# Finer-grained hi/lo weight splitting across the FFN loop and its hand-over to the next phase, with reordered attention output mixing

A Trainium2 kernel in raw Bass, reviewed for correctness before it was run.

## The reference

~~~python
import math
import jax, jax.numpy as jnp
from jax import lax
import numpy as np
D_MODEL = 1024
BATCH = 1
SEQ = 256
DEPTH = 2
CHUNK = 64
N_PREV_CHUNKS = 8
BAND = CHUNK * (N_PREV_CHUNKS + 1)
MAX_REL = 128
HEAD_DIM = 64
MIX_WIDTH = D_MODEL
D_SB = MIX_WIDTH // 2
D_CA = MIX_WIDTH - D_SB
H_SB = D_SB // HEAD_DIM
H_CA = D_CA // HEAD_DIM
SB_QBLOCK = 128
D_FF = int(round(8 * D_MODEL / 3 / 256)) * 256
FFN_RESIDUAL = 0.5
ALPHA = (2 * DEPTH) ** 0.25
BETA_INIT = (8 * DEPTH) ** -0.25
LN_EPS = 1e-5
RMS_EPS = 1e-6
kernel_name = "hybrid_stickbreak_chunkattn_macaron_deepnorm"
def layer_norm(x, g, b):
    xf = x.astype(jnp.float32)
    mu = jnp.mean(xf, axis=-1, keepdims=True)
    xc = xf - mu
    var = jnp.mean(xc * xc, axis=-1, keepdims=True)
    y = xc * lax.rsqrt(var + LN_EPS) * g.astype(jnp.float32) + b.astype(jnp.float32)
    return y.astype(x.dtype)
def swiglu(x, w_gate, w_up, w_down):
    return (jax.nn.silu(x @ w_gate) * (x @ w_up)) @ w_down
def head_rmsnorm(o, g):
    of = o.astype(jnp.float32)
    of = of * lax.rsqrt(jnp.mean(of * of, axis=-1, keepdims=True) + RMS_EPS)
    b, s, h, d = o.shape
    return (of.reshape(b, s, h * d) * g.astype(jnp.float32)).astype(o.dtype)
def stick_breaking_attention(q, k, v):
    seq = q.shape[2]
    scale = 1.0 / math.sqrt(q.shape[-1])
    outs = []
    for i in range(seq // SB_QBLOCK):
        q0 = i * SB_QBLOCK
        q1 = q0 + SB_QBLOCK
        qi = q[:, :, q0:q1]
        kp = k[:, :, :q1]
        vp = v[:, :, :q1]
        z = jnp.einsum('bhqd,bhkd->bhqk', qi, kp).astype(jnp.float32) * scale
        t_pos = q0 + jnp.arange(SB_QBLOCK)[:, None]
        s_pos = jnp.arange(q1)[None, :]
        causal = s_pos < t_pos
        log_keep = jnp.where(causal, jax.nn.log_sigmoid(-z), 0.0)
        log_surv = lax.cumsum(log_keep, axis=3, reverse=True) - log_keep
        w = jnp.where(causal, jnp.exp(jax.nn.log_sigmoid(z) + log_surv), 0.0)
        outs.append(jnp.einsum('bhqk,bhkd->bhqd', w.astype(v.dtype), vp))
    return jnp.concatenate(outs, axis=2)
def chunked_rel_attention(q, k, v, rel_bias):
    b, seq, h, d = q.shape
    n_chunks = seq // CHUNK
    pad = N_PREV_CHUNKS * CHUNK
    scale = 1.0 / math.sqrt(d)
    k_pad = jnp.pad(k, ((0, 0), (pad, 0), (0, 0), (0, 0)))
    v_pad = jnp.pad(v, ((0, 0), (pad, 0), (0, 0), (0, 0)))
    qi = jnp.arange(CHUNK)[:, None]
    kj = jnp.arange(BAND)[None, :]
    rel = qi + pad - kj
    bias = rel_bias[:, jnp.clip(rel, -MAX_REL, MAX_REL) + MAX_REL].astype(jnp.float32)
    neg = jnp.finfo(jnp.float32).min
    def one_chunk(c):
        start = c * CHUNK
        qc = lax.dynamic_slice_in_dim(q, start, CHUNK, axis=1)
        kc = lax.dynamic_slice_in_dim(k_pad, start, BAND, axis=1)
        vc = lax.dynamic_slice_in_dim(v_pad, start, BAND, axis=1)
        sc = jnp.einsum('bqhd,bkhd->bhqk', qc, kc).astype(jnp.float32) * scale + bias
        valid = (start - pad + jnp.arange(BAND)) >= 0
        sc = jnp.where(valid[None, None, None, :], sc, neg)
        p = jax.nn.softmax(sc, axis=-1).astype(v.dtype)
        return jnp.einsum('bhqk,bkhd->bqhd', p, vc)
    out = lax.map(one_chunk, jnp.arange(n_chunks))
    return jnp.moveaxis(out, 0, 1).reshape(b, seq, h, d)
def setup_inputs(seed: int = 0) -> dict:
    key = jax.random.key(seed)
    ks = jax.random.split(key, 32)
    f32 = jnp.float32
    L, D, F = DEPTH, D_MODEL, D_FF
    std_d = D ** -0.5
    std_f = F ** -0.5
    def nrm(k, shape, std):
        return jax.random.normal(k, shape, f32) * std
    def gain(k, shape):
        return 1.0 + 0.02 * jax.random.normal(k, shape, f32)
    x = jax.random.normal(ks[0], (BATCH, SEQ, D), f32)
    w_in = jnp.concatenate([
        nrm(ks[1], (L, D, D_SB), std_d),
        nrm(ks[2], (L, D, D_SB), std_d),
        nrm(ks[3], (L, D, D_SB), std_d * BETA_INIT),
        nrm(ks[4], (L, D, D_CA), std_d),
        nrm(ks[5], (L, D, D_CA), std_d),
        nrm(ks[6], (L, D, D_CA), std_d * BETA_INIT),
    ], axis=-1)
    return {
        "x": x,
        "ffn1_w_gate": nrm(ks[7], (L, D, F), std_d),
        "ffn1_w_up": nrm(ks[8], (L, D, F), std_d),
        "ffn1_w_down": nrm(ks[9], (L, F, D), std_f * BETA_INIT),
        "ln1_g": gain(ks[10], (L, D)),
        "ln1_b": 0.02 * jax.random.normal(ks[11], (L, D), f32),
        "w_in": w_in,
        "rel_bias": 0.1 * jax.random.normal(ks[12], (L, H_CA, 2 * MAX_REL + 1), f32),
        "sb_out_g": gain(ks[13], (L, D_SB)),
        "ca_out_g": gain(ks[14], (L, D_CA)),
        "w_out": nrm(ks[15], (L, MIX_WIDTH, D), MIX_WIDTH ** -0.5 * BETA_INIT),
        "ln2_g": gain(ks[16], (L, D)),
        "ln2_b": 0.02 * jax.random.normal(ks[17], (L, D), f32),
        "ffn2_w_gate": nrm(ks[18], (L, D, F), std_d),
        "ffn2_w_up": nrm(ks[19], (L, D, F), std_d),
        "ffn2_w_down": nrm(ks[20], (L, F, D), std_f * BETA_INIT),
        "ln3_g": gain(ks[21], (L, D)),
        "ln3_b": 0.02 * jax.random.normal(ks[22], (L, D), f32),
    }
def reference(x, ffn1_w_gate, ffn1_w_up, ffn1_w_down, ln1_g, ln1_b, w_in, rel_bias,
              sb_out_g, ca_out_g, w_out, ln2_g, ln2_b, ffn2_w_gate, ffn2_w_up,
              ffn2_w_down, ln3_g, ln3_b):
    b, seq, _ = x.shape
    cuts = [D_SB, 2 * D_SB, 3 * D_SB, 3 * D_SB + D_CA, 3 * D_SB + 2 * D_CA]
    for l in range(DEPTH):
        x = layer_norm(ALPHA * x + FFN_RESIDUAL * swiglu(x, ffn1_w_gate[l], ffn1_w_up[l], ffn1_w_down[l]),
                       ln1_g[l], ln1_b[l])
        h = x @ w_in[l]
        qa, ka, va, qb, kb, vb = jnp.split(h, cuts, axis=-1)
        to_bhsd = lambda t, nh: t.reshape(b, seq, nh, HEAD_DIM).transpose(0, 2, 1, 3)
        oa = stick_breaking_attention(to_bhsd(qa, H_SB), to_bhsd(ka, H_SB), to_bhsd(va, H_SB))
        oa = oa.transpose(0, 2, 1, 3)
        to_bshd = lambda t, nh: t.reshape(b, seq, nh, HEAD_DIM)
        ob = chunked_rel_attention(to_bshd(qb, H_CA), to_bshd(kb, H_CA), to_bshd(vb, H_CA), rel_bias[l])
        mixed = jnp.concatenate([head_rmsnorm(oa, sb_out_g[l]), head_rmsnorm(ob, ca_out_g[l])], axis=-1)
        x = layer_norm(ALPHA * x + mixed @ w_out[l], ln2_g[l], ln2_b[l])
        x = layer_norm(ALPHA * x + FFN_RESIDUAL * swiglu(x, ffn2_w_gate[l], ffn2_w_up[l], ffn2_w_down[l]),
                       ln3_g[l], ln3_b[l])
    return x
_drawn_inputs = setup_inputs
def setup_inputs(seed=0):
    import zlib
    import numpy as np
    out = dict(_drawn_inputs(seed))
    spreads = {}
    factors = {}
    for name, (base, spread) in spreads.items():
        noise = np.random.default_rng([zlib.crc32(name.encode()), seed]).standard_normal(out[name].shape)
        drawn = base * np.exp(spread * noise) if base else spread * noise
        out[name] = __import__('jax').numpy.asarray(drawn.astype(out[name].dtype))
    for name, factor in factors.items():
        out[name] = (out[name] * factor).astype(out[name].dtype)
    return out
~~~

## The kernel before

This version passed the check below.

Parts that the change does not touch are left out, as marked.

~~~python
from contextlib import ExitStack
import numpy as np
import concourse.bass as bass
from concourse import mybir
ALU = mybir.AluOpType
ACT = mybir.ActivationFunctionType
F32 = mybir.dt.float32
F32R = mybir.dt.float32r
AX_X = mybir.AxisListType.X
P = 128
D = 1024
T = 256
DEPTH = 2
F = 2816
HD = 64
HEADS = 8
MAX_REL = 128
BAND = 2 * MAX_REL + P
KC = D // P
FP = F // (2 * P)
UW = 2048
LN_EPS = 1e-5
RMS_EPS = 1e-6
ALPHA = float((2 * DEPTH) ** 0.25)
QSCALE = 1.0 / 8.0
NEG = -3.0e38
FFN_UNITS = 3 * FP
WIN_UNITS = 12
WOUT_UNITS = 4
UNITS = 2 * FFN_UNITS + WIN_UNITS + WOUT_UNITS
SLOT_AT = (UW, 2 * UW, 0, 3 * UW)
# ... lines 32 to 35 left out
SF = FP - 2
STRASSEN = {1: (5, 6), 2: (2, 1), 3: (6, 3), 4: (0, 2), 5: (1, 0), 6: (4, 5), 7: (3, 4)}
ATT0 = FFN_UNITS
FFN_BASE = (0, FFN_UNITS + WIN_UNITS + WOUT_UNITS)
# ... lines 40 to 48 left out
LN_MEAN, LN_STEPS = 3, 8
SLOT, FILLED, PER_LAYER = unit_slots()
W_OUT_AT = (0, 3, 2, 1)
W_IN_AT = (3, 0, 2, 1, 0, 3, 2, 1, 0, 3, 2, 1)
W_IN = [(kind, part, half) for kind, part in (("q", 0), ("k", 0), ("q", 1), ("k", 1), ("v", 0), ("v", 1))
        for half in range(2)]
EVEN, ODD = (0, 2, 4, 6), (1, 3, 5, 7)
SB_BANKS = [(1, EVEN), (1, ODD), (0, EVEN[:2]), (0, ODD[:2]), (0, EVEN[2:]), (0, ODD[2:])]
SB_LATER = {2: 0, 3: 1, 4: 0, 5: 1}
SP_AT = (0, 1, 2, 3, 2, 3)
CA_BANKS = [(0, EVEN), (0, ODD), (1, EVEN[:2]), (1, ODD[:2]), (1, EVEN[2:]), (1, ODD[2:])]
# ... lines 60 to 67 left out
def trunk(nc, x_in, first_in, stream, ln_gb, mix_g, rel_band, out):
    ctx = ExitStack()
    with ctx:
        def sb(name, shape, dt=F32):
            return ctx.enter_context(nc.sbuf_tensor(name, shape, dt))
        def flat(tile):
            return tile[:, :, :].rearrange("p a b -> p (a b)")
        def sem(name):
            return ctx.enter_context(nc.semaphore(name))
# ... lines 77 to 90 left out
        SP_HI = [flat(h_hi)[:, 0:512], flat(hl_hi), sp_hi[:, 0, :], sp_hi[:, 1, :]]
        SP_LO = [flat(h_lo)[:, 0:512], flat(hl_lo), sp_lo[:, 0, :], sp_lo[:, 1, :]]
# ... lines 93 to 116 left out
        bank = [ctx.enter_context(nc.psum_tensor(f"bank{i}", [P, 512], F32)) for i in range(8)]
        Y = [[bank[4], bank[5]], [bank[6], bank[7]]]
        M = {k: bank[k] for k in range(1, 8)}
        FFN_Y = [[M[7], M[5]], [M[2], M[6]]]
        Z = [bank[2], bank[3], bank[4], bank[5], bank[2], bank[3]]
        S = [bank[6], bank[7]]
        refine = [sg, spare]
        SS = [bank[2], bank[3]]
        O = [[bank[4], bank[5]], [bank[0], bank[1]]]
        raw_ready = [sem(f"raw_ready{s}") for s in range(3)]
        half_ready = sem("half_ready")
        hi_ready = sem("hi_ready")
        lo_ready = sem("lo_ready")
        unit_used = sem("unit_used")
        x_loaded = sem("x_loaded")
        chunk_ready = [sem(f"chunk_ready{q}") for q in range(6)]
        x_chunk_hi = sem("x_chunk_hi")
        x_chunk_lo = sem("x_chunk_lo")
        g1_half_ready = sem("g1_half_ready")
        first_hi = sem("first_hi")
        first_lo = sem("first_lo")
        consts = sem("consts")
        pool_steps = sem("pool_steps")
        xn_done = sem("xn_done")
        xt_done = sem("xt_done")
        xhi_done = sem("xhi_done")
# ... lines 143 to 224 left out
        HALVES = [slice(0, UW // 2), slice(UW // 2, UW)]
        CHUNKS = ((0, 1), (1, 2), (2, 3), (3, 4), (4, 6), (6, 8))
# ... lines 227 to 235 left out
        FIRST_HI = 2 * (len(CHUNKS) - 1)
        FIRST_LO = 2 * len(CHUNKS)
# ... lines 238 to 341 left out
        def _(act):
# ... lines 343 to 399 left out
            def ffn(l, f):
# ... lines 401 to 418 left out
                if r < 0:
                    for half, c in enumerate(HALVES):
                        act.wait_ge((g1_half_ready, raw_ready[2])[half], 16)
                        nc.scalar.activation(w_hi[:, at(2, c)], raw[:, 2, c],
                                             ACT.Copy).then_inc((first_hi, hi_ready)[half], 1)
                    silu(0, 0)
                    for half, c in enumerate(HALVES):
                        act.wait_ge((half_ready, raw_ready[0])[half], 16)
                        nc.scalar.activation(w_hi[:, at(0, c)], raw[:, 0, c],
                                             ACT.Copy).then_inc((first_hi, hi_ready)[half], 1)
                    high_h(0)
                    first_unit_hi()
                    split_differences_hi(l, f, 0)
                    silu(1, 2)
                else:
# ... lines 434 to 439 left out
                    nc.scalar.activation(h_pair, bank[6][:, :].rearrange("p (c b t) -> p c b t", c=2, b=2),
                                         ACT.Copy).then_inc(hf_done, 1)
                    split_differences_hi(l, f, 0)
                    act.wait_ge(row_h_done, 2 * (2 * l + f))
# ... lines 444 to 447 left out
                if r < 0:
                    act.wait_ge(consts, 10)
                    nc.scalar.activation(neg_r[:, :, :], table[:, 1:4, :], ACT.Copy).then_inc(neg_ready, 1)
                def step(j):
                    act.wait_ge(unit_used, used(l, base + 3 * j + 1))
                    split_last_parts_hi(l, f, j)
                    act.wait_ge(hf_done, it(l, f, j) + 1)
                    silu(j + 1, 3 * j + 2)
                def copy_up(j, c):
                    act.wait_ge(*((unit_used, used(l, base + 3 * j)) if c else
                                  (up_first, (2 * l + f) * (SF - 1) + j - 1)))
                    nc.scalar.activation(ez[:, c, :], bank[0][:, :], ACT.Copy).then_inc(up_copied, 1)
                def next_gate(j):
                    split_hi(l, base + 3 * j + 5, 2, first[2] + 1 + j)
                def next_unit(j, gate=True):
                    if gate:
                        next_gate(j)
                    act.wait_ge(raw_ready[1], loaded(l, 1, first[1] + 2 + j))
                    act.wait_ge(pure_used, (2 * l + f) * (SF - 1) + j + 1)
                    split_pure_hi()
# ... lines 468 to 473 left out
                    split_hi(l, base + 3 * j + 6, 0, first[0] + 2 + j)
                    act.wait_ge(unit_used, used(l, base + 3 * j + 4))
                    high_h(j + 1)
                act.sem_inc(up_copied, 2)
# ... lines 478 to 482 left out
                next_gate(SF - 1)
                copy_up(SF, 0)
                copy_up(SF, 1)
                split_hi(l, base + 3 * SF + 3, 0, first[0] + 1 + SF)
                act.wait_ge(unit_used, used(l, base + 3 * SF + 1))
                act.wait_ge(hf_done, it(l, f, SF) + 1)
                nc.scalar.activation(h_hi[:, 0:4, :].rearrange("p (c b) t -> p c b t", c=2), h_pair,
                                     ACT.Copy).then_inc(hhi_done, 1)
                split_hi(l, base + 3 * SF + 4, 1, first[1] + 1 + SF)
                silu(FP - 1, 3 * SF + 2)
                split_hi(l, base + 3 * SF + 5, 2, first[2] + 1 + SF)
                if r < 3 * DEPTH - 2:
                    split_hi(l, base + FFN_UNITS, 0, first[0] + FP, into=3, after=base + 3 * SF + 1)
                act.wait_ge(hf_done, it(l, f, FP - 1) + 1)
                nc.scalar.activation(hl_hi[:, :, :].rearrange("p c (b t) -> p c b t", b=2), h_pair,
                                     ACT.Copy).then_inc(hhi_done, 1)
                if r < 3 * DEPTH - 2:
                    split_second_hi(l, first[1] + FP, base + 3 * SF + 3, 0)
                nc.scalar.preload_act_table_set("natural_log_exp_and_others")
            def evacuate(l, a):
                kind, part, half = W_IN[a]
                two = bank[a % 2][:, :].rearrange("p (c t) -> p c t", c=2)
                act.wait_ge(unit_used, used(l, ATT0 + a))
                if kind == "q":
                    nc.scalar.activation(qT[:, 4 * part + 2 * half:4 * part + 2 * half + 2, :], two,
                                         ACT.Copy, scale=QSCALE).then_inc(unit_evac, 1)
                else:
                    nc.scalar.activation(kT[:, 4 * part + 2 * half:4 * part + 2 * half + 2, :], two,
                                         ACT.Copy).then_inc(unit_evac, 1)
            def evacuate_v(l, part, tb):
                act.wait_ge(*((unit_used, used(l, ATT0 + 9 + 2 * part)) if tb else (v_block, 2 * l + part + 1)))
                if part == 1 and tb == 1:
                    nc.scalar.activation(v[:, 1, 512:768], bank[1][:, 0:256], ACT.Copy).then_inc(v_last, 1)
                    nc.scalar.activation(v[:, 1, 768:1024], bank[1][:, 256:512], ACT.Copy).then_inc(unit_evac, 1)
                else:
                    nc.scalar.activation(v[:, tb, 512 * part:512 * part + 512], bank[tb][:, :],
                                         ACT.Copy).then_inc(unit_evac, 1)
            def log_keep(l, b):
                e = ez[:, b % 2, :]
# ... lines 522 to 529 left out
            def softplus_hi(l, b):
# ... lines 531 to 533 left out
                nc.scalar.activation(by_head(SP_HI[SP_AT[b]], SB_BANKS[b][1]), sb_view(stick_t, b),
                                     ACT.Copy).then_inc(sp_hi_done, 1)
            def weights(l, b):
                act.wait_ge(c_done, l * 6 + (b + 1))
# ... lines 538 to 554 left out
            def square_hi(l, part, i):
                act.wait_ge(sq_done, l * 4 + (2 * part + i + 1))
                nc.scalar.activation(SP_HI[i], ez[:, i, :], ACT.Copy).then_inc(sq_hi_done, 1)
            def head_rstd(l, part, i):
                g = l * 4 + (2 * part + i)
# ... lines 560 to 565 left out
            def turned(l, b):
                act.wait_ge(x_done, l * 6 + (b + 1))
                nc.scalar.activation(ca_view(soft_t, b), by_head(S[b % 2], CA_BANKS[b][1]),
                                     ACT.Copy).then_inc(pt_done, 1)
            def mixed_hi(l, part, i):
                act.wait_ge(unit_used, used(l, ATT0 + WIN_UNITS - 1))
                act.wait_ge(mix_done, l * 4 + (2 * part + i + 1))
                c = slice(4 * part + 2 * i, 4 * part + 2 * i + 2)
                nc.scalar.activation(xT_hi[:, c, :], qT[:, c, :], ACT.Copy).then_inc(mhi_done, 1)
            def attention(l):
# ... lines 576 to 584 left out
                for tb in range(2):
                    act.wait_ge(q_turned, 2 * l + tb + 1)
                    nc.scalar.activation(qT[:, 0:4, tb * P:(tb + 1) * P],
                                         bank[6 + tb][:, :].rearrange("p (c t) -> p c t", c=4),
                                         ACT.Copy).then_inc(unit_evac, 1)
                w_in_hi(l, 5)
                for a in range(2, 4):
# ... lines 592 to 645 left out
            for q in range(len(CHUNKS)):
                act.wait_ge(chunk_ready[q], 16)
                nc.scalar.activation(xT_hi[:, CHUNKS[q][0]:CHUNKS[q][1], :], x_chunk(q),
                                     ACT.Copy).then_inc(x_chunk_hi, 1)
                for s in range(2):
                    nc.scalar.activation(w_hi[:, at(s, w_chunk(q))], chunk_part(q, 1 + s),
                                         ACT.Copy).then_inc(hi_ready if q == len(CHUNKS) - 1 else first_hi, 1)
            for l in range(DEPTH):
                ffn(l, 0)
                after_ln(l, 0)
                attention(l)
                after_ln(l, 1)
                ffn(l, 1)
                after_ln(l, 2)
        @block.vector
        def _(dve):
            def split_lo(l, rel, slot):
                dve.wait_ge(hi_ready, l * UNITS + (rel + 1))
                nc.vector.tensor_tensor(w_lo[:, at(slot)], raw[:, slot, :], w_hi[:, at(slot)].bitcast(F32),
                                        ALU.subtract).then_inc(lo_ready, 1)
            def split_lo_into(l, rel, slot, into):
                dve.wait_ge(hi_ready, l * UNITS + (rel + 1))
                nc.vector.tensor_tensor(w_lo[:, at(into)], raw[:, slot, :], w_hi[:, at(into)].bitcast(F32),
                                        ALU.subtract).then_inc(lo_ready, 1)
            def weight_differences(l, f, j, filled):
                dve.wait_ge(raw_ready[1], loaded(l, 1, filled))
                dve.wait_ge(lo_ready, split(l, FFN_BASE[f] + 3 * j + 1))
                r = raw[:, 1, :].rearrange("p (c d) -> p c d", c=2)
                nc.vector.tensor_tensor(wsum[:, 0:1024], r[:, 1, :], r[:, 0, :], ALU.subtract).then_inc(wsum_done, 1)
            def weight_additions():
                r = raw[:, 1, :].rearrange("p (c d) -> p c d", c=2)
                nc.vector.tensor_tensor(wsum[:, 1024:2048].rearrange("p (c d) -> p c d", c=2),
                                        r[:, :, 0:512], r[:, :, 512:1024], ALU.add).then_inc(wsum_done, 1)
# ... lines 679 to 683 left out
            def split_pure_lo(l, f, j):
                c = at(1, seven(0, 2))
                dve.wait_ge(hi_part, 2 * strassen(l, f, j) + 1)
                nc.vector.tensor_tensor(w_lo[:, c], raw[:, 1, 512:1536], w_hi[:, c].bitcast(F32),
                                        ALU.subtract).then_inc(lo_part, 1)
            def split_differences_lo(l, f, j):
                c = at(1, seven(2, 2))
                dve.wait_ge(hi_part, 2 * strassen(l, f, j) + 2)
                nc.vector.tensor_tensor(w_lo[:, c], wsum[:, 0:1024], w_hi[:, c].bitcast(F32),
                                        ALU.subtract).then_inc(lo_part, 1)
            def split_last_parts_lo(l, rel):
                c = at(1, seven(4, 3))
                dve.wait_ge(hi_ready, l * UNITS + (rel + 1))
                nc.vector.tensor_tensor(w_lo[:, c], wsum[:, 1024:2560], w_hi[:, c].bitcast(F32),
                                        ALU.subtract).then_inc(lo_ready, 1)
            def split_half_lo(half, slot=0, into=0):
                c = HALVES[half]
                nc.vector.tensor_tensor(w_lo[:, at(into, c)], raw[:, slot, c], w_hi[:, at(into, c)].bitcast(F32),
                                        ALU.subtract).then_inc((first_lo, lo_ready)[half], 1)
            def split_second_lo(l, p, rel, into, halves=(0, 1)):
                for half in halves:
                    dve.wait_ge(*((hi_ready, l * UNITS + (rel + 1)) if half else
                                  (first_hi, phase(l, p) + FIRST_HI + 2)))
                    split_half_lo(half, 1, into)
            def w_out_lo(l, i):
                split_lo_into(l, ATT0 + WIN_UNITS + i, SLOT[ATT0 + WIN_UNITS + i], W_OUT_AT[i])
            def x_lo(count, groups):
                for g in groups:
                    tb, half = divmod(g, 2)
                    dve.wait_ge(xhi_done, (count - 1) * 4 + (g + 1))
                    part = slice(4 * half, 4 * half + 4), slice(tb * P, (tb + 1) * P)
                    nc.vector.tensor_tensor(xT_lo[:, part[0], part[1]],
                                            bank[g][:, :].rearrange("p (c t) -> p c t", c=4),
                                            xT_hi[:, part[0], part[1]].bitcast(F32),
                                            ALU.subtract).then_inc(xlo_done, 1)
            def layer_norm(l, p):
                dve.wait_ge(xn_done, phase(l, p) * 4 + 4)
# ... lines 721 to 728 left out
                for tb in range(2):
                    n = phase(l, p) * 2 + tb
                    k = [0]
                    def done(ins):
                        k[0] += 1
                        ins.then_inc(ln_step, 1)
                    def after(count):
                        dve.wait_ge(ln_step, n * LN_STEPS + count)
                    for half, cols in enumerate(halves):
# ... lines 738 to 766 left out
                    dve.wait_ge(rstd_done, n + 1)
                    y = lt[:, tb, 1:2]
                    done(nc.vector.tensor_scalar(lt[:, tb, 3:4], y, y, lt[:, tb, 2:3], ALU.mult, ALU.mult))
                    after(k[0])
                    done(nc.vector.tensor_scalar(lt[:, tb, 4:5], lt[:, tb, 3:4], 1.5, y, ALU.add, ALU.mult))
                    assert k[0] == LN_STEPS
                    after(k[0])
                    for half in range(2):
                        if half == 1 and more:
                            x_lo(phase(l, p + 1), (1,))
                        if tb == 1 or not final:
                            normalised(tb, half)
                    if p != 1 and not final and tb == 0:
                        split_second_lo(l, p + 1, FFN_BASE[p // 2] + FFN_UNITS + 1, 0, (1,))
                if not final:
                    x_lo(phase(l, p + 1), (2, 3))
            def gather(l, f, half_of):
                n = 2 * l + f
                def add(count, tb, half, m, op, first=False, after=0):
                    cols = slice(512 * half, 512 * half + 512)
                    dve.wait_ge(m_done, n * 5 + count)
                    if after:
                        dve.wait_ge(m_read, n * 8 + after)
                    nc.vector.scalar_tensor_tensor(out=xn[:, tb, cols], in0=xn[:, tb, cols],
                                                   scalar=ALPHA if first else 1.0, in1=M[m][:, :],
                                                   op0=ALU.mult, op1=op).then_inc(m_read, 1)
# ... lines 793 to 804 left out
            def ffn(l, f):
                base = FFN_BASE[f]
                def gated(j, rel, source, first=False):
                    if not first:
                        dve.wait_ge(hlo_done, it(l, f, j))
                    dve.wait_ge(silu_done, it(l, f, j) + 1)
                    dve.wait_ge(unit_used, used(l, base + rel))
                    four = "p (c b t) -> p c b t"
                    nc.vector.scalar_tensor_tensor(out=h_pair, in0=sg.rearrange(four, c=2, b=2), scalar=0.5,
                                                   in1=source[:, :].rearrange(four, c=2, b=2), op0=ALU.mult,
                                                   op1=ALU.mult).then_inc(hf_done, 1)
                def up_sum(j, c):
                    dve.wait_ge(up_copied, 2 * wide(l, f, j) + c + 1)
                    nc.vector.tensor_tensor(ez[:, c, 0:T], ez[:, c, 0:T], ez[:, c, T:2 * T],
                                            ALU.add).then_inc(up_summed, 1)
# ... lines 820 to 835 left out
                def low_h(j):
                    dve.wait_ge(hhi_done, it(l, f, j) + 1)
                    nc.vector.tensor_tensor(h_lo[:, :, :], hs[:, 1:8, :], h_hi[:, :, :].bitcast(F32),
                                            ALU.subtract).then_inc(hlo_done, 1)
                def gated_rows(r, tb):
                    dve.wait_ge(*((silu_done, it(l, f, 0) + 1) if tb else (row_silu, r + 1)))
# ... lines 842 to 846 left out
                if r < 0:
                    for half in range(2):
                        dve.wait_ge(*((hi_ready, 3) if half else (first_hi, FIRST_HI + 1)))
                        split_half_lo(half, 2, 2)
                    gated(0, 1, bank[7], first=True)
                    h_sums(0)
                    for half in range(2):
                        dve.wait_ge(*((hi_ready, 4) if half else (first_hi, FIRST_HI + 2)))
                        split_half_lo(half)
                    weight_sums(l, f, 0, FILLED[base + 1] + 1)
# ... lines 857 to 870 left out
                for j in range(1):
                    split_last_parts_lo(l, base + 3 * j + 4)
                    if j == 0 and r < 0:
                        gated(j + 1, 3 * j + 3, bank[6])
                        split_lo(l, base + 3 * j + 5, 2)
                        weight_sums(l, f, j + 1, FILLED[base + 1] + 2 + j)
                    elif j == 0:
                        split_lo(l, base + 3 * j + 5, 2)
                        gated(j + 1, 3 * j + 3, bank[7])
                        weight_sums(l, f, j + 1, FILLED[base + 1] + 2 + j)
                    h_sums(j + 1)
                    split_pure_lo(l, f, j + 1)
                    if r < 0:
                        low_h(j + 1)
                        split_lo(l, base + 3 * j + 6, 0)
                        split_differences_lo(l, f, j + 1)
                    else:
                        split_differences_lo(l, f, j + 1)
                        low_h(j + 1)
                        split_lo(l, base + 3 * j + 6, 0)
                with dve.Fori(1, SF - 1) as j:
                    split_last_parts_lo(l, base + 3 * j + 4)
                    weight_sums(l, f, j + 1, FILLED[base + 1] + 2 + j)
                    split_pure_lo(l, f, j + 1)
                    split_lo(l, base + 3 * j + 5, 2)
                    up_sum(j + 1, 0)
                    split_differences_lo(l, f, j + 1)
                    up_sum(j + 1, 1)
                    h_sums(j + 1)
                    split_lo(l, base + 3 * j + 6, 0)
                    low_h(j + 1)
                split_last_parts_lo(l, base + 3 * SF + 1)
                split_lo(l, base + 3 * SF + 2, 2)
                gather(l, f, 0)
                up_sum(SF, 0)
                gather(l, f, 1)
                up_sum(SF, 1)
                gather(l, f, 2)
                split_lo(l, base + 3 * SF + 3, 0)
                dve.wait_ge(hhi_done, it(l, f, SF) + 1)
                nc.vector.tensor_tensor(h_lo[:, 0:4, :].rearrange("p (c b) t -> p c b t", c=2), h_pair,
                                        h_hi[:, 0:4, :].bitcast(F32).rearrange("p (c b) t -> p c b t", c=2),
                                        ALU.subtract).then_inc(hlo_done, 1)
                split_lo(l, base + 3 * SF + 4, 1)
                split_lo(l, base + 3 * SF + 5, 2)
                last = 2 * l + f == 2 * DEPTH - 1
                gated(FP - 1, 3 * SF + 3, bank[4])
                if not last:
                    dve.wait_ge(hi_ready, l * UNITS + (base + FFN_UNITS + 1))
                    c = at(3, HALVES[0])
                    nc.vector.tensor_tensor(w_lo[:, c], raw[:, 0, HALVES[0]], w_hi[:, c].bitcast(F32), ALU.subtract)
                dve.wait_ge(hhi_done, it(l, f, FP - 1) + 1)
                nc.vector.tensor_tensor(hl_lo[:, :, :].rearrange("p c (b t) -> p c b t", b=2), h_pair,
                                        hl_hi[:, :, :].bitcast(F32).rearrange("p c (b t) -> p c b t", b=2),
                                        ALU.subtract).then_inc(hlo_done, 1)
                if not last:
                    c = at(3, HALVES[1])
                    nc.vector.tensor_tensor(w_lo[:, c], raw[:, 0, HALVES[1]], w_hi[:, c].bitcast(F32),
                                            ALU.subtract).then_inc(lo_ready, 1)
                    split_second_lo(l, 2 * f + 1, base + FFN_UNITS + 1, 0, (0,))
            def w_in_lo(l, a):
                split_lo_into(l, ATT0 + a, SLOT[ATT0 + a], W_IN_AT[a])
            def softplus(l, b):
                dve.wait_ge(lz_done, l * 6 + (b + 1))
                nc.vector.scalar_tensor_tensor(out=sb_view(stick_t, b), in0=by_head(Z[b], SB_BANKS[b][1]),
                                               scalar=0.0, in1=by_head(ez[:, b % 2, :], SB_BANKS[b][1]),
                                               op0=ALU.max, op1=ALU.add).then_inc(sp_done, 1)
            def softplus_lo(l, b):
                heads = SB_BANKS[b][1]
                dve.wait_ge(sp_hi_done, l * 6 + (b + 1))
                nc.vector.tensor_tensor(by_head(SP_LO[SP_AT[b]], heads), sb_view(stick_t, b),
                                        by_head(SP_HI[SP_AT[b]], heads).bitcast(F32),
                                        ALU.subtract).then_inc(sp_lo_done, 1)
            def score_sum(l, b):
                qb, heads = CA_BANKS[b]
# ... lines 946 to 970 left out
            def square_lo(l, part, i):
                dve.wait_ge(sq_hi_done, l * 4 + (2 * part + i + 1))
                nc.vector.tensor_tensor(SP_LO[i], ez[:, i, :], SP_HI[i].bitcast(F32),
                                        ALU.subtract).then_inc(sq_lo_done, 1)
            def mix_rstd(l, part, i):
                g = l * 4 + (2 * part + i)
                y2, y = refine[i], ez[:, i, :]
# ... lines 978 to 983 left out
                nc.vector.scalar_tensor_tensor(out=y, in0=y2, scalar=-3.0, in1=y,
                                               op0=ALU.add, op1=ALU.mult).then_inc(newton, 1)
            def mix_heads(l, part, i):
                g = l * 4 + (2 * part + i)
                dve.wait_ge(newton, 2 * g + 2)
# ... lines 989 to 994 left out
            def mixed_lo(l, part, i):
                dve.wait_ge(mhi_done, l * 4 + (2 * part + i + 1))
                c = slice(4 * part + 2 * i, 4 * part + 2 * i + 2)
                nc.vector.tensor_tensor(xT_lo[:, c, :], qT[:, c, :], xT_hi[:, c, :].bitcast(F32),
                                        ALU.subtract).then_inc(mlo_done, 1)
            def attention(l):
                for a in range(2, 7):
# ... lines 1002 to 1036 left out
                w_out_lo(l, 1)
                turned(l, 3)
                mix_rstd(l, 0, 0)
                mix_heads(l, 0, 0)
                mix_rstd(l, 0, 1)
                mixed_lo(l, 0, 0)
                mix_heads(l, 0, 1)
                w_out_lo(l, 2)
                square_lo(l, 1, 0)
                square_lo(l, 1, 1)
                mixed_lo(l, 0, 1)
                w_out_lo(l, 3)
                for i in range(2):
                    mix_rstd(l, 1, i)
                    mix_heads(l, 1, i)
                mixed_lo(l, 1, 0)
                mixed_lo(l, 1, 1)
                split_lo_into(l, FFN_BASE[1], 0, 0)
                split_second_lo(l, 2, FFN_BASE[1] + 1, 3)
            for q in range(len(CHUNKS)):
                k = slice(CHUNKS[q][0], CHUNKS[q][1])
                dve.wait_ge(x_chunk_hi, q + 1)
                nc.vector.tensor_tensor(xT_lo[:, k, :], x_chunk(q), xT_hi[:, k, :].bitcast(F32),
                                        ALU.subtract).then_inc(x_chunk_lo, 1)
                for s in range(2):
                    c = at(s, w_chunk(q))
                    last = q == len(CHUNKS) - 1
                    dve.wait_ge(*((hi_ready, s + 1) if last else (first_hi, 2 * q + s + 1)))
                    nc.vector.tensor_tensor(w_lo[:, c], chunk_part(q, 1 + s), w_hi[:, c].bitcast(F32),
                                            ALU.subtract).then_inc(first_lo, 1)
            for l in range(DEPTH):
                ffn(l, 0)
# ... lines 1069 to 1074 left out
        def _(pe):
            def three(o, w, x, start, stop, again=False):
                nc.tensor.matmul(o, w[0], x[0], start=start, stop=False, skip_group_check=again)
                nc.tensor.matmul(o, w[0], x[1], start=False, stop=False, skip_group_check=again)
                return nc.tensor.matmul(o, w[1], x[0], start=False, stop=stop, skip_group_check=again)
            def columns(l, rel, slot, out_bank, halves=(0, 1)):
                pe.wait_ge(lo_ready, split(l, rel))
                for c in halves:
                    for kc in range(KC):
# ... lines 1084 to 1086 left out
                if halves[-1] == 1:
                    last.then_inc(unit_used, 1)
                return last
            def value_rows(l, part, tb, half):
                a = 8 + 2 * part
                if half == 0:
                    pe.wait_ge(unit_evac, l * WIN_UNITS + (a + tb - 1))
                    pe.wait_ge(lo_ready, split(l, ATT0 + a + 1))
                t = slice(tb * P, (tb + 1) * P)
                c0 = UW if part == 0 else 0
# ... lines 1097 to 1102 left out
                if half == 1:
                    last.then_inc(*((unit_used, 2) if tb else (v_block, 1)))
            def down(slot, hi, lo, c0, tbs, start=False, stop=False, halves=(0, 1), turn=None):
                for tb in tbs:
                    for half in halves:
# ... lines 1108 to 1132 left out
            def row_products(l, rel, tb, count, turn=None):
# ... lines 1134 to 1136 left out
                def product(x, part, kc, start=False, stop=False):
                    return plain(o, x[:, kc, t], w[part][:, :, kc * 256:(kc + 1) * 256], start, stop)
                pe.wait_ge(hi_ready, l * UNITS + (rel + 2))
                for half in range(2):
                    pe.wait_ge(xhi_done, (count - 1) * 4 + (2 * tb + half + 1))
                    for kc in range(4 * half, 4 * half + 4):
                        product(xT_hi, 0, kc, start=kc == 0)
                pe.wait_ge(lo_ready, split(l, rel + 1))
                for kc in range(KC):
                    product(xT_hi, 1, kc)
# ... lines 1147 to 1155 left out
                else:
                    last.then_inc(unit_used, 2)
            def first_pair(l, rel, count, units):
                turn_x(0, count, 1)
# ... lines 1160 to 1162 left out
            def first_three(l):
                def products(slot, into, kcs, w, x):
                    for c in range(2):
                        for kc in kcs:
# ... lines 1167 to 1170 left out
                    return last
                def all_three(slot, into, kcs, x_lo_at, w_lo_at):
                    products(slot, into, kcs, w_hi, xT_hi)
                    if x_lo_at:
# ... lines 1175 to 1178 left out
                for q, (k0, k1) in enumerate(CHUNKS):
                    pe.wait_ge(x_chunk_hi, q + 1)
                    final = q == len(CHUNKS) - 1
                    for s, into in ((0, bank[0]), (1, bank[7])):
                        pe.wait_ge(*((hi_ready, s + 1) if final else (first_hi, 2 * q + s + 1)))
                        last = all_three(s, into, range(k0, k1), 0 if s else q + 1,
                                         (first_lo, 2 * q + s + 1))
                        if final:
                            last.then_inc(unit_used, 1)
                pe.wait_ge(silu_done, it(l, 0, 0) + 1)
                for half in range(2):
                    pe.wait_ge(*((hi_ready, 3) if half else (first_hi, FIRST_HI + 1)))
                    last = all_three(2, bank[0], range(4 * half, 4 * half + 4), 0,
                                     (lo_ready, split(0, 2)) if half else (first_lo, FIRST_LO + 1))
                last.then_inc(unit_used, 1)
            def fill(count):
                for i in range(count):
# ... lines 1196 to 1198 left out
            def last_used(n, units):
                pe.wait_ge(y_done, n * 4 + 4)
                pe.sem_inc(unit_used, units)
            def ffn(l, f, count):
                base = FFN_BASE[f]
                def gate(j):
                    pe.wait_ge(silu_done, it(l, f, j) + 1)
                    pe.wait_ge(up_copied, 2 * wide(l, f, j) + 2)
                    columns(l, base + 3 * j + 2, 2, bank[0])
                def up_half(j, c):
                    if c == 0:
                        pe.wait_ge(silu_done, it(l, f, j) + 2)
                        pe.wait_ge(lo_ready, split(l, base + 3 * j + 3))
                    else:
                        pe.wait_ge(up_copied, 2 * wide(l, f, j + 1) + 1)
                    for kc in range(KC):
                        w = at(0, slice(kc * 256 + c * P, kc * 256 + (c + 1) * P))
                        if kc % 2 == 0:
                            plain(bank[0][:, :], w_hi[:, w], xT[:, :, kc, :], start=kc == 0)
                            last = plain(bank[0][:, 0:T], w_lo[:, w], xT_hi[:, kc, :])
                        else:
                            plain(bank[0][:, 0:T], w_lo[:, w], xT_hi[:, kc, :])
                            last = plain(bank[0][:, :], w_hi[:, w], xT[:, :, kc, :], stop=kc == KC - 1)
                    last.then_inc(unit_used if c else up_first, 1)
                def product(m, start, signal=None):
                    a, b = STRASSEN[m]
# ... lines 1225 to 1229 left out
                def step(j, start=False, stop=False):
# ... lines 1231 to 1241 left out
                    up_half(j, 1)
                    pe.wait_ge(lo_ready, split(l, base + 3 * j + 4))
                    product(1, start, finished)
                    product(6, start)
# ... lines 1246 to 1264 left out
                for i, m in enumerate(order):
# ... lines 1266 to 1269 left out
                    elif i == 4:
                        pe.wait_ge(lo_ready, split(l, base + 4))
                    elif i == 6:
                        pe.wait_ge(hf_done, it(l, f, 1) + 1)
# ... lines 1274 to 1279 left out
                columns(l, base + 3 * SF + 3, 0, bank[4])
                pe.wait_ge(hlo_done, it(l, f, FP - 1))
                pe.wait_ge(lo_ready, split(l, base + FFN_UNITS - 2))
                pe.wait_ge(m_read, (2 * l + f) * 8 + 8)
                hl = [t[:, :, :].rearrange("p c (b t) -> p (c b) t", b=2) for t in (hl_hi, hl_lo)]
# ... lines 1285 to 1451 left out
_ARGS = ["x", "ffn1_w_gate", "ffn1_w_up", "ffn1_w_down", "ln1_g", "ln1_b", "w_in", "rel_bias", "sb_out_g",
# ... lines 1453 to 1473 left out
def kernel(**inputs):
# ... lines 1475 to 1498 left out
    args = [nc.dram_tensor(k, a.shape, F32, kind="ExternalInput").ap() for k, a in arrays.items()]
    out = nc.dram_tensor("out", (T, D), F32, kind="ExternalOutput").ap()
# ... lines 1501 to 1504 left out
~~~

## The change

The change lets the tensor engine start sooner on weights whose low parts are only half computed. The low part of each "up" unit that `up_half` reads is produced in two column halves, and a new semaphore `up_lo_first` lets `up_half(j, 0)` run after the first half. The first unit of the next phase is also split in two halves, with `next_first_hi` releasing the early half to the vector engine before the last gating. The second unit's low part is finished before the layer norm, and `mixed_lo(l, 1, 0)` is slotted between the last two head mixes to shorten the attention tail.

~~~diff
--- before.py
+++ after.py
@@ -125,9 +125,11 @@
         O = [[bank[4], bank[5]], [bank[0], bank[1]]]
         raw_ready = [sem(f"raw_ready{s}") for s in range(3)]
         half_ready = sem("half_ready")
         hi_ready = sem("hi_ready")
+        next_first_hi = sem("next_first_hi")
         lo_ready = sem("lo_ready")
+        up_lo_first = sem("up_lo_first")
         unit_used = sem("unit_used")
         x_loaded = sem("x_loaded")
         chunk_ready = [sem(f"chunk_ready{q}") for q in range(6)]
         x_chunk_hi = sem("x_chunk_hi")
@@ -491,9 +493,13 @@
                 split_hi(l, base + 3 * SF + 4, 1, first[1] + 1 + SF)
                 silu(FP - 1, 3 * SF + 2)
                 split_hi(l, base + 3 * SF + 5, 2, first[2] + 1 + SF)
                 if r < 3 * DEPTH - 2:
-                    split_hi(l, base + FFN_UNITS, 0, first[0] + FP, into=3, after=base + 3 * SF + 1)
+                    act.wait_ge(half_ready, loaded(l, 0, first[0] + FP))
+                    act.wait_ge(unit_used, used(l, base + 3 * SF + 1))
+                    for c, ready, done in zip(HALVES, (half_ready, raw_ready[0]), (next_first_hi, hi_ready)):
+                        act.wait_ge(ready, loaded(l, 0, first[0] + FP))
+                        nc.scalar.activation(w_hi[:, at(3, c)], raw[:, 0, c], ACT.Copy).then_inc(done, 1)
                 act.wait_ge(hf_done, it(l, f, FP - 1) + 1)
                 nc.scalar.activation(hl_hi[:, :, :].rearrange("p c (b t) -> p c b t", b=2), h_pair,
                                      ACT.Copy).then_inc(hhi_done, 1)
                 if r < 3 * DEPTH - 2:
@@ -662,8 +668,15 @@
             def split_lo(l, rel, slot):
                 dve.wait_ge(hi_ready, l * UNITS + (rel + 1))
                 nc.vector.tensor_tensor(w_lo[:, at(slot)], raw[:, slot, :], w_hi[:, at(slot)].bitcast(F32),
                                         ALU.subtract).then_inc(lo_ready, 1)
+            def split_up_lo(l, rel, c):
+                cols = slice(c * P, (c + 1) * P)
+                dve.wait_ge(hi_ready, l * UNITS + (rel + 1))
+                raw_c, hi_c, lo_c = (t.rearrange("p (k d) -> p k d", k=KC)[:, :, cols]
+                                     for t in (raw[:, 0, :], w_hi[:, at(0)], w_lo[:, at(0)]))
+                nc.vector.tensor_tensor(lo_c, raw_c, hi_c.bitcast(F32),
+                                        ALU.subtract).then_inc((up_lo_first, lo_ready)[c], 1)
             def split_lo_into(l, rel, slot, into):
                 dve.wait_ge(hi_ready, l * UNITS + (rel + 1))
                 nc.vector.tensor_tensor(w_lo[:, at(into)], raw[:, slot, :], w_hi[:, at(into)].bitcast(F32),
                                         ALU.subtract).then_inc(lo_ready, 1)
@@ -699,10 +712,10 @@
             def split_half_lo(half, slot=0, into=0):
                 c = HALVES[half]
                 nc.vector.tensor_tensor(w_lo[:, at(into, c)], raw[:, slot, c], w_hi[:, at(into, c)].bitcast(F32),
                                         ALU.subtract).then_inc((first_lo, lo_ready)[half], 1)
-            def split_second_lo(l, p, rel, into, halves=(0, 1)):
-                for half in halves:
+            def split_second_lo(l, p, rel, into):
+                for half in range(2):
                     dve.wait_ge(*((hi_ready, l * UNITS + (rel + 1)) if half else
                                   (first_hi, phase(l, p) + FIRST_HI + 2)))
                     split_half_lo(half, 1, into)
             def w_out_lo(l, i):
@@ -775,10 +788,8 @@
                         if half == 1 and more:
                             x_lo(phase(l, p + 1), (1,))
                         if tb == 1 or not final:
                             normalised(tb, half)
-                    if p != 1 and not final and tb == 0:
-                        split_second_lo(l, p + 1, FFN_BASE[p // 2] + FFN_UNITS + 1, 0, (1,))
                 if not final:
                     x_lo(phase(l, p + 1), (2, 3))
             def gather(l, f, half_of):
                 n = 2 * l + f
@@ -881,14 +892,16 @@
                     h_sums(j + 1)
                     split_pure_lo(l, f, j + 1)
                     if r < 0:
                         low_h(j + 1)
-                        split_lo(l, base + 3 * j + 6, 0)
+                        split_up_lo(l, base + 3 * j + 6, 0)
+                        split_up_lo(l, base + 3 * j + 6, 1)
                         split_differences_lo(l, f, j + 1)
                     else:
                         split_differences_lo(l, f, j + 1)
                         low_h(j + 1)
-                        split_lo(l, base + 3 * j + 6, 0)
+                        split_up_lo(l, base + 3 * j + 6, 0)
+                        split_up_lo(l, base + 3 * j + 6, 1)
                 with dve.Fori(1, SF - 1) as j:
                     split_last_parts_lo(l, base + 3 * j + 4)
                     weight_sums(l, f, j + 1, FILLED[base + 1] + 2 + j)
                     split_pure_lo(l, f, j + 1)
@@ -896,10 +909,11 @@
                     up_sum(j + 1, 0)
                     split_differences_lo(l, f, j + 1)
                     up_sum(j + 1, 1)
                     h_sums(j + 1)
-                    split_lo(l, base + 3 * j + 6, 0)
+                    split_up_lo(l, base + 3 * j + 6, 0)
                     low_h(j + 1)
+                    split_up_lo(l, base + 3 * j + 6, 1)
                 split_last_parts_lo(l, base + 3 * SF + 1)
                 split_lo(l, base + 3 * SF + 2, 2)
                 gather(l, f, 0)
                 up_sum(SF, 0)
@@ -913,22 +927,24 @@
                                         ALU.subtract).then_inc(hlo_done, 1)
                 split_lo(l, base + 3 * SF + 4, 1)
                 split_lo(l, base + 3 * SF + 5, 2)
                 last = 2 * l + f == 2 * DEPTH - 1
+                if not last:
+                    dve.wait_ge(next_first_hi, 2 * l + f + 1)
+                    c = at(3, HALVES[0])
+                    nc.vector.tensor_tensor(w_lo[:, c], raw[:, 0, HALVES[0]], w_hi[:, c].bitcast(F32), ALU.subtract)
                 gated(FP - 1, 3 * SF + 3, bank[4])
                 if not last:
                     dve.wait_ge(hi_ready, l * UNITS + (base + FFN_UNITS + 1))
-                    c = at(3, HALVES[0])
-                    nc.vector.tensor_tensor(w_lo[:, c], raw[:, 0, HALVES[0]], w_hi[:, c].bitcast(F32), ALU.subtract)
+                    c = at(3, HALVES[1])
+                    nc.vector.tensor_tensor(w_lo[:, c], raw[:, 0, HALVES[1]], w_hi[:, c].bitcast(F32),
+                                            ALU.subtract).then_inc(lo_ready, 1)
                 dve.wait_ge(hhi_done, it(l, f, FP - 1) + 1)
                 nc.vector.tensor_tensor(hl_lo[:, :, :].rearrange("p c (b t) -> p c b t", b=2), h_pair,
                                         hl_hi[:, :, :].bitcast(F32).rearrange("p c (b t) -> p c b t", b=2),
                                         ALU.subtract).then_inc(hlo_done, 1)
                 if not last:
-                    c = at(3, HALVES[1])
-                    nc.vector.tensor_tensor(w_lo[:, c], raw[:, 0, HALVES[1]], w_hi[:, c].bitcast(F32),
-                                            ALU.subtract).then_inc(lo_ready, 1)
-                    split_second_lo(l, 2 * f + 1, base + FFN_UNITS + 1, 0, (0,))
+                    split_second_lo(l, 2 * f + 1, base + FFN_UNITS + 1, 0)
             def w_in_lo(l, a):
                 split_lo_into(l, ATT0 + a, SLOT[ATT0 + a], W_IN_AT[a])
             def softplus(l, b):
                 dve.wait_ge(lz_done, l * 6 + (b + 1))
@@ -1045,12 +1061,13 @@
                 square_lo(l, 1, 0)
                 square_lo(l, 1, 1)
                 mixed_lo(l, 0, 1)
                 w_out_lo(l, 3)
-                for i in range(2):
-                    mix_rstd(l, 1, i)
-                    mix_heads(l, 1, i)
+                mix_rstd(l, 1, 0)
+                mix_heads(l, 1, 0)
+                mix_rstd(l, 1, 1)
                 mixed_lo(l, 1, 0)
+                mix_heads(l, 1, 1)
                 mixed_lo(l, 1, 1)
                 split_lo_into(l, FFN_BASE[1], 0, 0)
                 split_second_lo(l, 2, FFN_BASE[1] + 1, 3)
             for q in range(len(CHUNKS)):
@@ -1207,10 +1224,11 @@
                     columns(l, base + 3 * j + 2, 2, bank[0])
                 def up_half(j, c):
                     if c == 0:
                         pe.wait_ge(silu_done, it(l, f, j) + 2)
+                        pe.wait_ge(up_lo_first, wide(l, f, j) + 1)
+                    else:
                         pe.wait_ge(lo_ready, split(l, base + 3 * j + 3))
-                    else:
                         pe.wait_ge(up_copied, 2 * wide(l, f, j + 1) + 1)
                     for kc in range(KC):
                         w = at(0, slice(kc * 256 + c * P, kc * 256 + (c + 1) * P))
                         if kc % 2 == 0:
~~~

## The check

The check is the build for the chip, then a run in the instruction-level simulator with its race detector on. The run must end, and the outputs must be finite and agree with the reference within bounds. The ways it can end:

A. it passes
B. a data race: two accesses to the same memory (SBUF, PSUM or DRAM) that nothing orders, a PSUM bank conflict among them
C. a semaphore race: a wait that different increments can meet, or an increment or clear that is not ordered with a wait and can change what the wait sees
D. deadlock or hang: instructions wait on each other for ever, whether the build finds the cycle, the simulator stops, or the run times out
E. NaN or inf turns up in an output or on the way
F. wrong values: finite, but they differ from the reference by more than the check allows
G. a read of memory that was never written or still holds another tile's data, or an access out of bounds
H. the build refuses the kernel: no space, an operand or instruction that the hardware rules do not allow, or a check of the builder such as low-precision accumulation
I. the chip stops the program with an error

## The review, before the run

**Riskiest: `up_lo_first`.** It is written by DVE in `split_up_lo(..., 0)` and read by PE in `up_half(j, 0)`:

`pe.wait_ge(up_lo_first, wide(l, f, j) + 1)`

Increments per FFN, with F = 2816, FP = 11 and SF = 9: the prologue `for j in range(1)` gives one. `dve.Fori(1, SF - 1)` runs j = 1..7 and gives seven. That is SF - 1 = 8 per FFN, for units base+6 to base+27. After the call that serves `up_half(j, 0)`, the count is 8n + j, where n = 2l + f.

`wide` is not shown, but its older uses fix it. `up_copied` receives `act.sem_inc(up_copied, 2)` once per FFN. It also receives two increments for each of `copy_up(2)` to `copy_up(9)`, matching `up_sum(j + 1, ...)` in the loop and `up_sum(SF, ...)` after it. That makes 2 + 16 = 18 = 2·SF per FFN.

The waits are `2 * wide(l, f, j) + c + 1`, so `wide` must be n·SF + j - 1. The version before passed, so a different stride is not plausible. The code also supports this at `up_first`: eight increments per FFN, with the wait written out as `(2 * l + f) * (SF - 1) + j - 1` instead of `wide`.

- FFN 0: PE waits for j and DVE supplies j, which is correct.
- FFN 1 (l=0, f=1): PE waits for 9 + j and DVE supplies 8 + j.

At n = 1, j = 1 the wait is for 10. The eight increments of FFN 0 plus the prologue give 9. The tenth is `split_up_lo` in the first Fori trip, which follows `up_sum(j + 1, 0)`, that is `up_sum(2, 0)`.

That `up_sum` waits for `copy_up(2, 0)` on ACT. The copy waits for `up_first` from PE's `up_half(1, 0)`, which is the instruction being held. The result is a cycle PE → DVE → ACT → PE. Even without it, j = 8 would need 17 of 16 possible increments. No other increment of `up_lo_first` exists in the change.

**`next_first_hi`.** ACT increments it once per FFN except the last (`r < 3 * DEPTH - 2`). DVE waits for `2 * l + f + 1`, that is 1, 2, 3, so the counts match. ACT increments it before its own wait on `hf_done` for `FP - 1`, so moving the DVE wait ahead of `gated(FP - 1, ...)` makes no cycle. The reuse of `at(3)`, which overlaps the seven Strassen parts, is ordered by `unit_used >= used(l, base + 3 * SF + 1)`.

**`half_ready`.** It is now waited on with `loaded(l, 0, first[0] + FP)`. This assumes every slot-0 fill signals it alongside `raw_ready[0]`. The DMA side is not visible, so this stays a secondary doubt, and a wrong count here would also hang.

**`split_second_lo`.** Both halves now run at the end of the FFN. ACT's `split_second_hi` precedes the layer norm and depends on nothing later in DVE. Order and totals of `lo_ready` and `first_lo` are unchanged. The visible callers match the new signature.

**Layout of `split_up_lo`.** The view [P, 8, 256] sliced at c·128 selects kc·256 + c·128, exactly the columns that `up_half` reads. The strided `bitcast(F32)` has a precedent in `x_lo`. Both halves wait on `hi_ready` for the unit. Their union equals the old write, so nothing is left unwritten.

**`lo_ready` for up units.** It fires once, on c = 1, so `split(...)` counts hold. In the loop it now follows `low_h(j + 1)`. That needs only PE's step j, not the new unit, so it is safe.

**Mixing order.** `mixed_lo(l, 1, 0)` before `mix_heads(l, 1, 1)` repeats the part-0 pattern. `newton`, `mix_done` and `mhi_done` keep their increment order.

**Numerics.** The subtractions are the same and are only partitioned differently.

The place that deserves least trust is the `up_lo_first` threshold from the second FFN on.

Chances: A 7%, B 2%, C 2%, D 86%, E 0.5%, F 1%, G 0.5%, H 1%, I 0%.

Forecast: D.

## The result

The version deadlocked.

~~~text
DeadlockException: Deadlock detected!
simulate(): machine quiescent with 39 timeline(s) still parked — deadlock:
  core 0 I-1103: parked on SemWait { wait: SyncWait { sync_type: semaphore, id: 143, ant_name: Some("up_first"), wait_mode: sem_ge_reg, wait_value: None, wait_reg: Some("Activation_tmp_1100") }, receive_overhead_ns: 8 }
  core 0 I-2387: parked on SemWait { wait: SyncWait { sync_type: semaphore, id: 144, ant_name: Some("up_copied"), wait_mode: sem_ge_reg, wait_value: None, wait_reg: Some("DVE_tmp_2384") }, receive_overhead_ns: 7 }
  core 0 I-2389: parked on DeviceAcquire { device: Engine { engine: DVE, component: WAIT_STAGE }, role: OTHER, parts: DeviceParts { mask: 65535, mode: 0 } }
  core 0 I-4972: parked on DeviceAcquire { device: Engine { engine: PE, component: WAIT_STAGE }, role: OTHER, parts: DeviceParts { mask: 65535, mode: 0 } }
  core 0 I-4972: parked on SemWait { wait: SyncWait { sync_type: semaphore, id: 107, ant_name: Some("up_lo_first"), wait_mode: sem_ge_reg, wait_value: None, wait_reg: Some("PE_tmp_4955") }, receive_overhead_ns: 29 }
  core 0 I-4973: parked on DeviceAcquire { device: Engine { engine: PE, component: WAIT_STAGE }, role: OTHER, parts: DeviceParts { mask: 65535, mode: 0 } }
  core 0 I-4974: parked on DeviceAcquire { device: Engine { engine: PE, component: WAIT_STAGE }, role: OTHER, parts: DeviceParts { mask: 65535, mode: 0 } }
  core 0 I-4975: parked on DeviceAcquire { device: Engine { engine: PE, component: WAIT_STAGE }, role: OTHER, parts: DeviceParts { mask: 65535, mode: 0 } }
  core 0 I-4976: parked on DeviceAcquire { device: Engine { engine: PE, component: WAIT_STAGE }, role: OTHER, parts: DeviceParts { mask: 65535, mode: 0 } }
  core 0 I-4977: parked on DeviceAcquire { device: Engine { engine: PE, component: WAIT_STAGE }, role: OTHER, parts: DeviceParts { mask: 65535, mode: 0 } }
  core 0 I-4978: parked on DeviceAcquire { device: Engine { engine: PE, component: WAIT_STAGE }, role: OTHER, parts: DeviceParts { mask: 65535, mode: 0 } }
  core 0 I-4979: parked on DeviceAcquire { device: Engine { engine: PE, component: WAIT_STAGE }, role: OTHER, parts: DeviceParts { mask: 65535, mode: 0 } }
  core 0 I-4985: parked on DeviceAcquire { device: E
~~~

## The repair

A later version passed the same check. Against the failing version:

~~~diff
--- before.py
+++ after.py
@@ -1219,19 +1219,19 @@
             def ffn(l, f, count):
                 base = FFN_BASE[f]
                 def gate(j):
                     pe.wait_ge(silu_done, it(l, f, j) + 1)
                     pe.wait_ge(up_copied, 2 * wide(l, f, j) + 2)
                     columns(l, base + 3 * j + 2, 2, bank[0])
                 def up_half(j, c):
                     if c == 0:
                         pe.wait_ge(silu_done, it(l, f, j) + 2)
-                        pe.wait_ge(up_lo_first, wide(l, f, j) + 1)
+                        pe.wait_ge(up_lo_first, (2 * l + f) * (SF - 1) + j)
                     else:
                         pe.wait_ge(lo_ready, split(l, base + 3 * j + 3))
                         pe.wait_ge(up_copied, 2 * wide(l, f, j + 1) + 1)
                     for kc in range(KC):
                         w = at(0, slice(kc * 256 + c * P, kc * 256 + (c + 1) * P))
                         if kc % 2 == 0:
                             plain(bank[0][:, :], w_hi[:, w], xT[:, :, kc, :], start=kc == 0)
                             last = plain(bank[0][:, 0:T], w_lo[:, w], xT_hi[:, kc, :])
                         else:
~~~

## Why

**The counts.** F = 2816 gives FP = 11, and `SF = FP - 2` gives 9. Let n = 2l + f. Unit base + 3j + 3 belongs to `up_half(j, ...)`.

DVE raises `up_lo_first` only in `split_up_lo(..., 0)`. The prologue `for j in range(1)` calls it once, and `with dve.Fori(1, SF - 1) as j:` calls it in seven trips. That makes 8 = SF - 1 per FFN, so the increment that serves `up_half(j, 0)` brings the count to 8n + j.

PE waits with `pe.wait_ge(up_lo_first, wide(l, f, j) + 1)`. The body of `wide` is among the lines left out, but its older uses give its stride. `up_copied` gets `act.sem_inc(up_copied, 2)` once per FFN and two increments for each copied pair from 2 to SF. That is 18 = 2·SF per FFN, and it is waited on at `2 * wide(l, f, j) + c + 1`. So `wide` is 9n + j - 1, and PE waits for 9n + j.

In the first FFN the two agree. From the second on, PE asks for n increments too many.

**The cycle at n = 1, j = 1.** In code order:

- PE: `up_half(1, 0)` waits for `up_lo_first` ≥ 10. After that wait come its matmuls, whose last one raises `up_first`.
- ACT: `copy_up(2, 0)` waits for `up_first` ≥ 8 + 1 = 9, then raises `up_copied`. The first FFN left `up_first` at 8.
- DVE: the first FFN gave 8 increments of `up_lo_first` and the second one's prologue gives the ninth. In the first `Fori` trip `up_sum(2, 0)` waits for `up_copied` ≥ 21, while 18 + 2 = 20 have come. The tenth increment of `up_lo_first` stands later in that same trip.

PE therefore waits for DVE, DVE for ACT and ACT for PE. In the part of the tool's list that is printed, the parked semaphore waits are these three: `up_lo_first` with a PE register, `up_copied` with a DVE register and `up_first` with an Activation register. The `DeviceAcquire` entries printed on PE and DVE are for those engines' wait stages. Apart from the one for I-4972, which bears the id of the parked PE wait itself, they fit instructions queued behind a parked wait.

**The repair.** Its only changed line is `pe.wait_ge(up_lo_first, (2 * l + f) * (SF - 1) + j)`, which waits for 8n + j. At n = 1, j = 1 this is 9, which the prologue already supplies.

It cures the fault and does not silence the check. The threshold is now the count that the matching `split_up_lo(..., 0)` produces, so PE still cannot read the first column half before it is written. The later version passed.

The rest of the change stands unaltered in the passing version. These parts of it have no part in the fault: `next_first_hi`, the two-half split into `at(3)`, `split_second_lo` without its `halves` argument, the column views in `split_up_lo`, and the new order of `mix_heads` and `mixed_lo`.

**Not settled.** The tool prints registers and no wait values, so the FFN and the trip come from the arithmetic. The printed list also breaks off before its end.

## On a chip

It would most likely hang on a chip too: the thresholds and increments are fixed by the code, and no timing supplies the missing tenth increment while PE is held. The Trainium skill's page "Debugging Trainium Hangs" names an unsatisfiable set of semaphore waits as a usual cause of a kernel hang. This version was not run on a chip.

## The review in hindsight

The review was right, and named both the cause and the letter. The deciding step was to count the new semaphore by itself (one from the prologue, seven from the loop, so eight per FFN) and to set that against a helper whose stride it recovered from `up_copied`, which gets eighteen per FFN. Writing out the first two FFNs then showed 8 + j against 9 + j, where checking the first alone would have shown agreement.

It also went past the mismatch to the cycle through `up_sum`, `copy_up` and `up_first`, and the semaphores of that cycle, `up_lo_first`, `up_copied` and `up_first`, are the three named in the printed part of the tool's list. It pointed to the neighbouring wait `(2 * l + f) * (SF - 1) + j - 1` as written out, without `wide`, for a semaphore with eight increments per FFN, and the repair uses that stride.

Its secondary doubt about `half_ready` was open on the lines shown. The passing version keeps that wait unchanged, so in the simulator it holds. No real flaw shows.

## What to carry to other kernels

When a new semaphore borrows an index helper from an older one, count the increments the new semaphore gets per outer pass and the amount by which the borrowed threshold, factors included, rises per outer pass; if the two differ, the threshold is wrong on some pass. Evaluate the threshold on the second outer pass as well as the first, because here both formulas agree on the first and drift apart by one on each later pass. When a wait comes out too high, follow the increment it lacks back through the other engines to see whether it stands behind something the waiter itself must signal.
